# A change to a kernel

A Trainium2 kernel in Tile for eight cores. Each change is traced through the code before it is run; then its result is given, and at the end why.

## The inputs

From the reference program:

~~~python
D_MODEL = 2048
BATCH = 1
SEQ = 256
DEPTH = 2
HEAD_DIM = 128
SGU_GROUPS = 8
SGU_CHUNK = 128
SGU_WIDTH = SGU_GROUPS * HEAD_DIM
NSA_HEADS = 8
NSA_KV_GROUPS = 2
NSA_REP = NSA_HEADS // NSA_KV_GROUPS
NSA_WIDTH = NSA_HEADS * HEAD_DIM
KV_WIDTH = NSA_KV_GROUPS * HEAD_DIM
CMP_LEN = 32
CMP_STRIDE = 16
SLC_LEN = 64
SLC_TOP_N = 16
WINDOW = 512
Q_BLOCK = 128
N_BRANCH = 3
FORCE_SCORE = 1e9
EVEN_IN_WIDTH = 2 * SGU_WIDTH + NSA_WIDTH + 6 * KV_WIDTH + N_BRANCH * NSA_HEADS
EVEN_MIX_WIDTH = SGU_WIDTH + NSA_WIDTH
CONV_WIDTH = D_MODEL
CONV_K = 3
D_FF = -(-8 * D_MODEL // (3 * 256)) * 256
N_EVEN = (DEPTH + 1) // 2
N_ODD = DEPTH // 2
EPS = 1e-6
NEG = -1e30
kernel_name = 'hybrid_sgu_nsa_shortconv_trunk'
_drawn_inputs = setup_float32
def setup_float32(seed: int = 0) -> dict:
    key = jax.random.key(0)
    ks = jax.random.split(key, 24)
    nrm = lambda k, shape, fan_in: jax.random.normal(k, shape, jnp.float32) * fan_in ** -0.5
    gain = lambda k, shape: 1.0 + 0.1 * jax.random.normal(k, shape, jnp.float32)
    return {
        'x': jax.random.normal(ks[0], (BATCH, SEQ, D_MODEL), jnp.float32),
        'norm_mix': gain(ks[1], (DEPTH, D_MODEL)),
        'norm_ffn': gain(ks[2], (DEPTH, D_MODEL)),
        'norm_f': gain(ks[3], (D_MODEL,)),
        'w_in_ab': nrm(ks[4], (N_EVEN, D_MODEL, EVEN_IN_WIDTH), D_MODEL),
        'w_out_ab': nrm(ks[5], (N_EVEN, EVEN_MIX_WIDTH, D_MODEL), EVEN_MIX_WIDTH),
        'sgu_w': nrm(ks[6], (N_EVEN, SGU_GROUPS, SGU_CHUNK, SGU_CHUNK), SGU_CHUNK),
        'sgu_b': gain(ks[7], (N_EVEN, SGU_GROUPS, SGU_CHUNK)),
        'sgu_g': gain(ks[8], (N_EVEN, SGU_GROUPS, HEAD_DIM)),
        'cmp_pe_k': 0.1 * jax.random.normal(ks[9], (N_EVEN, CMP_LEN, HEAD_DIM), jnp.float32),
        'cmp_w1_k': nrm(ks[10], (N_EVEN, CMP_LEN, HEAD_DIM, HEAD_DIM), CMP_LEN * HEAD_DIM),
        'cmp_w2_k': nrm(ks[11], (N_EVEN, HEAD_DIM, HEAD_DIM), HEAD_DIM),
        'cmp_pe_v': 0.1 * jax.random.normal(ks[12], (N_EVEN, CMP_LEN, HEAD_DIM), jnp.float32),
        'cmp_w1_v': nrm(ks[13], (N_EVEN, CMP_LEN, HEAD_DIM, HEAD_DIM), CMP_LEN * HEAD_DIM),
        'cmp_w2_v': nrm(ks[14], (N_EVEN, HEAD_DIM, HEAD_DIM), HEAD_DIM),
        'w_in_c': nrm(ks[15], (N_ODD, D_MODEL, 3 * CONV_WIDTH), D_MODEL),
        'conv_w': nrm(ks[16], (N_ODD, CONV_K, CONV_WIDTH), CONV_K),
        'w_out_c': nrm(ks[17], (N_ODD, CONV_WIDTH, D_MODEL), CONV_WIDTH),
        'w_gate': nrm(ks[18], (DEPTH, D_MODEL, D_FF), D_MODEL),
        'w_up': nrm(ks[19], (DEPTH, D_MODEL, D_FF), D_MODEL),
        'w_down': nrm(ks[20], (DEPTH, D_FF, D_MODEL), D_FF),
    }
def setup_float32(seed=0):
    import zlib
    import numpy as np
    out = dict(_drawn_inputs(seed))
    spreads = {}
    factors = {'cmp_pe_k': 8.0}
    for name, (base, spread) in spreads.items():
        noise = np.random.default_rng([zlib.crc32(name.encode()), seed]).standard_normal(out[name].shape)
        drawn = base * np.exp(spread * noise) if base else spread * noise
        out[name] = __import__('jax').numpy.asarray(drawn.astype(out[name].dtype))
    for name, factor in factors.items():
        out[name] = (out[name] * factor).astype(out[name].dtype)
    return out
def setup_inputs():
    return {k: jnp.asarray(v).astype(jnp.bfloat16) for k, v in setup_float32(0).items()}
~~~

## The kernel

This version passes the check below. Parts that the changes do not touch are left out, as marked.

~~~python
import numpy as np
import ml_dtypes
import concourse.bass as bass
import concourse.tile as tile
from concourse import mybir
BF = mybir.dt.bfloat16
F32 = mybir.dt.float32
AF = mybir.ActivationFunctionType
ALU = mybir.AluOpType
AX = mybir.AxisListType
GR = [list(range(8))]
ALL = ("core_a", "core_b", "hbm")
EPS = 1e-6
FLIGHT = 1650000
NEG = -1e30
# ... lines 16 to 33 left out
def _const_bf():
    c = np.zeros((128, 704), np.float32)
    p = np.arange(128)
    c[:, 0:128] = np.eye(128)
    c[p, 128 + p % 16] = 1.0
    c[p, 176 + p % 16] = 1.0
    c[:, 192:320] = (p[None, :] <= p[:, None]).astype(np.float32)
    c[:, 320:448] = 1.0
# ... lines 42 to 73 stand in the diff
    with st:
        st.enter_context(tc.manual_schedule(engines={PE, ACT, DVE, SP}))
        keep = st.enter_context(tc.sbuf_pool(name="keep", bufs=1))
        psp = st.enter_context(tc.psum_pool(name="psp", bufs=1))
        def ps(bank, shape, dt=F32):
            return psp.tile(shape, dt, tag=f"b{bank}", name=f"ps{bank}_{nc.next_id()}")
        def sb(pool, shape, dt, name):
# ... lines 81 to 89 stand in the diff
        epsc = sb(keep, [128, 1], F32, "epsc")
        nc.gpsimd.memset(epsc[:], EPS)
        tiny = sb(keep, [128, 1], BF, "tiny")
        gfull = sb(keep, [128, 256], F32, "gfull")
        gcol = sb(keep, [128, 3, 2, 8], F32, "gcol")
        ones = sb(keep, [128, 128], F32, "ones")
        nc.vector.memset(ones[:], 1.0)
        junkw = sb(keep, [128, 512], BF, "junkw")
        nc.vector.memset(junkw[:], 0.0)
        hres = [sb(keep, [128, 256], F32, f"hres{h}") for h in range(2)]
        xres = [sb(keep, [128, 256], BF, f"xres{h}") for h in range(2)]
        wo1 = sb(keep, [128, 2, 2048], BF, "wo1")
        gw = sb(keep, [128, 16, 2, 704], BF, "gw")
        FIRST = (3, 3)
        cwf = sb(keep, [128, 2, 3], F32, "cwf")
        wd = [sb(keep, [128, 5, 2048], BF, f"wd{l}") for l in range(1)]
        wd5 = [sb(keep, [128, 2048], BF, f"wd5{l}") for l in range(1)]
        todo = []
        lm = [None]
        def after_mm(n):
            issue(n, lm[0])
# ... lines 111 to 113 left out
        def issue(n, gate=None):
            for _ in range(min(n, len(todo))):
                o, i = todo.pop(0)
                size = 2 * int(np.prod(o.shape))
                d = dma(out=o, in_=i)
                after = [gate] if gate is not None else []
                total = size
                for prev, psize in reversed(flight):
                    total += psize
                    if total > FLIGHT:
                        after.append(prev)
                        break
                flight.append((d, size))
                for g in after:
                    tc.add_manual_dep(
                        d.ins,
                        g.ins.name,
                        mybir.DependencyInfo(mybir.DependencyClass.Sync, mybir.DependencyReason.DATA),
                        reason="exchange first",
                    )
        def want_x(l, c0, c1):
            for q in range(4):
                for j, nm in enumerate(("w_gate", "w_up")):
                    todo.append(
                        (
                            gw[:, 4 * q : 4 * q + 4, j, c0:c1],
                            ins[nm][l, 512 * q : 512 * q + 512, c0:c1].rearrange("(k p) c -> p k c", p=128),
                        )
                    )
        def want_wd(l):
            for j in range(5):
                for e in range(2):
                    cs = slice(1024 * e, 1024 * e + 1024)
# ... lines 147 to 157 left out
        def keep_busy(n, bank):
            o = ps(bank, [128, 512])
            for _ in range(n):
                nc.tensor.matmul(o[:], lhsT=junkw[:, 0:128], rhs=junkw[:], start=True, stop=True)
# ... lines 162 to 175 left out
        rdiag = [sb(wk, [128, 16], F32, f"rdiag{h}") for h in range(2)]
# ... lines 177 to 179 left out
        yT = [sb(keep, [128, 2, 128], BF, f"yT{h}") for h in range(2)]
        p1 = ExitStack()
        with p1:
            P1 = p1.enter_context(tc.sbuf_pool(name="P1", bufs=1))
            a = pid % 2
            rows = [bass.ds((pid % 2) * 1024, 1024), bass.ds(((pid + 1) % 2) * 1024, 1024)]
            xt = [sb(P1, [128, 2, 1024], BF, f"xt{h}") for h in range(2)]
            g16 = [sb(P1, [8, 128], BF, f"g16{e}") for e in range(2)]
            nc.scalar.dma_start(out=cb[:], in_=cbd[:, :])
            def load_x(e):
                for h in range(2):
                    dma(out=xt[h][:, e, :], in_=x[0, 128 * h : 128 * h + 128, rows[e]])
# ... lines 192 to 197 left out
            dma(
                out=wkvb[:],
                in_=w_in[0, rows[0], bass.ds((pid // 2) * 256 + 3584, 256)].rearrange("(k p) c -> p k c", p=128),
            )
            wkva = sb(P1, [128, 8, 512], BF, "wkva")
            def load_kva(q):
                dma(
                    out=wkva[:, 4 * q : 4 * q + 4, :],
                    in_=w_in[0, bass.ds((pid % 2) * 1024 + 512 * q, 512), 3072:3584].rearrange(
# ... lines 207 to 212 left out
            pe_sb = sb(P1, [8, 2, 128], BF, "pe_sb")
            w1 = sb(P1, [128, 2, 8, 128], BF, "w1")
            w2 = sb(P1, [128, 2, 128], BF, "w2")
            lq = bass.ds((pid // 2) * 8, 8)
            for k, nm in enumerate("kv"):
                dma(out=pe_sb[:, k, :], in_=ins["cmp_pe_" + nm][0, lq, :])
            for k, nm in enumerate("kv"):
                dma(out=w1[:, k, :, :], in_=ins["cmp_w1_" + nm][0, lq, :, :].rearrange("l d e -> d l e"))
            sw = sb(P1, [128, 128], BF, "sw")
            nc.scalar.dma_start(out=sw[:], in_=ins["sgu_w"][0, 0, :, :])
            for k, nm in enumerate("kv"):
                nc.scalar.dma_start(out=w2[:, k, :], in_=ins["cmp_w2_" + nm][0, :, :])
# ... lines 225 to 227 left out
            nc.scalar.dma_start(out=sg[:], in_=ins["sgu_g"][0, :, :].to_broadcast([128, 128]))
            def wcol(name, off, w=128):
                t = sb(P1, [128, 16, w], BF, name)
                for e in range(2):
                    todo.append(
                        (
                            t[:, 8 * e : 8 * e + 8, :],
                            w_in[0, rows[e], bass.ds(pid * w + off, w)].rearrange("(k p) c -> p k c", p=128),
                        )
# ... lines 237 to 243 stand in the diff
            ):
                todo.append((g8[:, j, :], src.rearrange("(i f) -> i f", f=256)))
            cw_ = sb(P1, [128, 2, 3], BF, "cw_")
# ... lines 247 to 258 stand in the diff
                )
            keep_busy(8, 6)
            gT = sb(P1, [128, 16], F32, "gT")
# ... lines 262 to 267 stand in the diff
                nc.tensor.transpose(o[:], g16[e][:], ident[0:8, 0:8])
                nc.vector.tensor_copy(out=gT[:, 8 * e : 8 * e + 8], in_=o[:])
            def transposes(e, q0=None, later=None):
                for q in range(2) if q0 is None else (q0,):
                    for h in range(2):
                        pt = ps((0, 1, 5, 6)[nbank[0] % 4], [128, 4, 128], BF)
                        nbank[0] += 1
                        for j in range(4):
                            k = 4 * q + j
                            nc.tensor.transpose(pt[:, j, :], xt[h][:, e, 128 * k : 128 * k + 128], ident)
                        k0 = 8 * e + 4 * q
                        def evac(pt=pt, h=h, k0=k0):
                            nc.vector.tensor_tensor(
                                out=hnT[:, k0 : k0 + 4, 128 * h : 128 * h + 128],
                                in0=pt[:],
                                in1=gT[:, k0 : k0 + 4].unsqueeze(2).to_broadcast([128, 4, 128]),
                                op=ALU.mult,
# ... lines 285 to 287 left out
                        else:
                            later.append(evac)
            def squares(e):
                for h in range(2):
                    nc.scalar.activation(
                        out=junk[:], in_=xt[h][:, e, :], func=AF.Square, accum_out=ssx[:, e, h : h + 1]
                    )
            def proj(o, w, c0, nk):
                for k in range(nk):
                    nc.tensor.matmul(
                        o, lhsT=w[:, k, c0 : c0 + 128], rhs=hnT[:, k, :], start=k == 0, stop=k == nk - 1
                    )
            squares(0)
            gain(0)
            transposes(0)
# ... lines 303 to 309 stand in the diff
                nc.scalar.activation(out=tiny[:], in_=epsc[:], func=func)
            table(AF.Gelu_apprx_tanh)
            swm = sb(P1, [128, 128], BF, "swm")
# ... lines 313 to 325 stand in the diff
                            rhs=hnT[:, k, :],
                            start=k == 0 and g == 0,
                            stop=k == 7 and g == 1,
                        )
            proj_kva(0, 0)
            gain(1)
# ... lines 332 to 337 stand in the diff
            rbp = ps(7, [128, 2, 128])
            for h in range(2):
                diag = sb(P1, [128, 128], F32, f"diag{h}")
                nc.vector.tensor_scalar(
                    out=diag[:], in0=ident, scalar1=rx[:, h : h + 1], scalar2=None, op0=ALU.mult
                )
                nc.tensor.matmul(rbp[:, h, :], lhsT=ones[:], rhs=diag[:], start=True, stop=True)
            proj_kva(1, 1)
# ... lines 346 to 383 stand in the diff
            with tc.collective(replica_groups=GR, shared_outs=[every[:]], sems=1, stream="kv") as cc:
                inc = cc.remote_dma_broadcast_einops(
                    every[:],
                    msg[:].rearrange("p g s f -> p (g s) f"),
                    remote_sem=cc.sems[0],
                    rearrange="R p S f -> S p R f",
                )
                cc.wait_inc(cc.sems[0], inc, acquire=[every[:]])
            issue(1, kvgate)
            issue(len(todo))
            swTp = ps(7, [128, 128], BF)
            nc.tensor.transpose(swTp[:], swm[:], ident)
            swT = sb(P1, [128, 128], BF, "swT")
            nc.scalar.copy(out=swT[:], in_=swTp[:])
# ... lines 398 to 404 stand in the diff
                    nc.tensor.transpose(gp[:, j, b, :], g8[:, j, 128 * b : 128 * b + 128], ident[0:8, 0:8])
            nc.scalar.copy(out=gcol[:], in_=gp[:])
# ... lines 407 to 520 stand in the diff
                ptp = ps(h, [128, 2 * (h + 1) + 1, 128], BF)
                for b in range(2):
                    for kt in range(h + 1):
                        nc.tensor.transpose(
                            ptp[:, b * (h + 1) + kt, :], pr[:, b, 128 * kt : 128 * kt + 128], ident
                        )
                nc.tensor.transpose(ptp[0:15, 2 * (h + 1), :], prc[:], ident)
                pT = sb(P1, [128, 2 * (h + 1), 128], BF, f"pT{h}")
                nc.vector.tensor_copy(out=pT[:], in_=ptp[:, 0 : 2 * (h + 1), :])
                pcT = sb(P1, [15, 128], BF, f"pcT{h}")
                nc.vector.tensor_copy(out=pcT[:], in_=ptp[0:15, 2 * (h + 1), :])
                S[h].update(pT=pT, pcT=pcT)
            def out_o(h):
                pT, pcT = S[h]["pT"], S[h]["pcT"]
                op_ = ps((2, 3)[h], [128, 128])
                first = True
                for b in range(2):
                    for kt in range(h + 1):
                        nc.tensor.matmul(
                            op_[:], lhsT=vt[:, b, kt, :], rhs=pT[:, b * (h + 1) + kt, :], start=first, stop=False
                        )
                        first = False
# ... lines 543 to 557 stand in the diff
                    nc.tensor.matmul(
                        gtp[:, h, :],
                        lhsT=hnT[:, k, 128 * h : 128 * h + 128],
                        rhs=wg[:, k, :],
# ... lines 562 to 584 stand in the diff
                    for k in range(8 * e, 8 * e + 8):
                        nc.tensor.matmul(
                            vp[:, h, :],
                            lhsT=hnT[:, k, 128 * h : 128 * h + 128],
                            rhs=wv[:, k, :],
                            start=k == 0 and h == 0,
# ... lines 591 to 598 stand in the diff
                    out=vg[:, h, :], in_=vp[:, h, :], func=AF.Gelu_apprx_tanh, scale=rx[:, h : h + 1]
                )
            ssv = sb(P1, [128, 2], F32, "ssv")
            rv = sb(P1, [128, 2], F32, "rv")
            for h in range(2):
                nc.scalar.activation(
                    out=junk[:, 0:128], in_=vg[:, h, :], func=AF.Square, accum_out=ssv[:, h : h + 1]
                )
            rstd_of(rv[:], ssv[:], 128)
            up = ps(5, [128, 256])
# ... lines 609 to 639 stand in the diff
            i, b = k // 2, k % 2
            return hT[h][:, :, b, 16 * i : 16 * i + 16]
        class Chain:
            def __init__(self, h, gi_, last=False):
                self.h, self.gi, self.last = h, gi_, last
# ... lines 645 to 647 left out
            def n0(self):
                self.bank = ps(7, [128, 512])
                self.begun = True
                mm(
# ... lines 652 to 658 stand in the diff
            def evac(self, c, o):
                d = send[self.h][:, 512 * c : 512 * c + 512]
                if c % 2 == 0:
                    nc.scalar.copy(out=d, in_=o[:])
                else:
                    self.sent = nc.vector.tensor_copy(out=d, in_=o[:])
            def scatter(self, part=None):
                h = self.h
                cs = (slice(0, 2048), slice(0, 1024), slice(1024, 2048))[0 if part is None else part + 1]
                dst, src = recv[h][:, cs], send[h][:, cs]
                with tc.collective(replica_groups=GR, shared_outs=[dst], sems=1, stream=f"rs{h}{part}") as cc:
                    inc = cc.remote_dma_broadcast_einops(
                        dst, src, remote_sem=cc.sems[0], rearrange="R (S t) f -> S (R t) f"
# ... lines 672 to 674 left out
            def n1(self):
                h = self.h
                if self.bank is None:
                    self.bank = ps(6 if self.gi == 0 and h == 1 else 7, [128, 512])
                sp = self.bank
                for e in range(2):
                    for j in range(4):
                        i = 2 * j + e
                        mm(
                            sp[32 * j : 32 * j + 32, 0:256],
                            lhsT=cb[:, 128 + 32 * e : 160 + 32 * e],
# ... lines 686 to 690 left out
                if self.begun:
                    nc.scalar.activation(out=jk[h][:], in_=sp[:, 0:256], func=AF.Square, accum_out=ssq[h][:])
                    nc.vector.tensor_tensor(out=hres[h][:], in0=sp[:, 0:256], in1=gfull[:], op=ALU.mult)
                    return
                if not self.last:
                    nc.vector.tensor_tensor(out=hn[h][:], in0=self.old[:], in1=sp[:, 0:256], op=ALU.add)
                    nc.vector.tensor_tensor(out=hres[h][:], in0=self.old[:], in1=sp[:, 0:256], op=ALU.add)
                else:
                    nc.vector.tensor_tensor(out=hres[h][:], in0=hres[h][:], in1=sp[:, 0:256], op=ALU.add)
                nc.scalar.activation(out=jk[h][:], in_=hres[h][:], func=AF.Square, accum_out=ssq[h][:])
            def n2(self):
# ... lines 702 to 705 left out
                for b in range(2):
                    mm(
                        tp[:, 256 + 128 * b : 384 + 128 * b],
                        lhsT=hn[h][:, 128 * b : 128 * b + 128],
                        rhs=ident,
# ... lines 711 to 713 left out
                gate = nc.vector.tensor_tensor(
                    out=amsg[h][:].rearrange("p (b i t) -> p b i t", b=2, i=8),
                    in0=tp[:, 256:512].rearrange("p (b i t) -> p b i t", b=2, i=8),
                    in1=gcol[:, self.gi, :, :].unsqueeze(3).to_broadcast([128, 2, 8, 16]),
                    op=ALU.mult,
                )
                dst = hT[h][:].rearrange("p r b t -> p r (b t)")
                with tc.collective(replica_groups=GR, shared_outs=[dst], sems=1, stream=f"ag{h}") as cc:
                    inc = cc.remote_dma_broadcast_einops(
                        dst, amsg[h][:], remote_sem=cc.sems[0], repeat="R p f -> S p R f"
                    )
                    cc.wait_inc(cc.sems[0], inc, acquire=[dst])
                return gate
            def n3(self):
                h = self.h
                if self.last:
                    sqt = ps(1, [128, 1]) if self.begun else None
                    sq = sqt[:] if self.begun else self.bank[:, 256:257]
                    mm(sq, lhsT=m8, rhs=ssq[h][:], start=True, stop=True)
                    r = rst[h][:, 0:1]
                else:
                    sq = self.bank[:, 0:1]
                    mm(sq, lhsT=m8, rhs=ssq[h][:], start=True, stop=True)
                    r = rcol[h][:]
                if self.begun:
                    nc.scalar.activation(out=r, in_=sq, func=AF.Sqrt, scale=1.0 / 2048, bias=epsc[:])
                    nc.vector.reciprocal(out=r, in_=r)
                else:
                    nc.vector.tensor_scalar(
                        out=r, in0=sq, scalar1=1.0 / 2048, scalar2=EPS, op0=ALU.mult, op1=ALU.add
                    )
                    nc.gpsimd.tensor_tensor(out=r, in0=r, in1=nhalf[:, 0 : r.shape[1]], op=ALU.pow)
                if self.last:
                    if self.begun:
                        nc.scalar.activation(
                            out=hn[h][:, 128:256], in_=hres[h][:, 128:256], func=AF.Copy, scale=r
                        )
                        nc.vector.tensor_scalar(
                            out=hn[h][:, 0:128], in0=hres[h][:, 0:128], scalar1=r, scalar2=None, op0=ALU.mult
                        )
                    else:
                        nc.vector.scalar_tensor_tensor(
                            out=hn[h][:], in0=hres[h][:], scalar=r, in1=gfull[:], op0=ALU.mult, op1=ALU.mult
                        )
                    fin = recv[h]
                    for p in range(2):
                        cs = slice(1024 * p, 1024 * p + 1024)
                        dst = fin[:, cs]
                        with tc.collective(replica_groups=GR, shared_outs=[dst], sems=1, stream=f"out{h}{p}") as cc:
                            inc = cc.remote_dma_broadcast_einops(
# ... lines 764 to 766 left out
                                repeat="R (i t) f -> S (R t) (i f)",
                                sizes=dict(t=16),
                            )
# ... lines 770 to 776 stand in the diff
                sent = nc.scalar.copy(out=rst[h][:], in_=self.bank[:, 16:32])
                with tc.collective(replica_groups=GR, shared_outs=[rtok[h][:]], sems=1, stream=f"r{h}") as cc:
                    inc = cc.remote_dma_broadcast_einops(
                        rtok[h][:], rst[h][:], remote_sem=cc.sems[0], repeat="R p f -> S p R f"
# ... lines 781 to 793 left out
        def rb_of(h, n):
            return rtok[h][:].rearrange("p r t -> p (r t)").unsqueeze(1).to_broadcast([128, n, 128])
        def gu(h, c0, n, pg, pu, within, shared, ks=range(16)):
            for k in ks:
# ... lines 798 to 808 left out
        def gu_first(h, l, mid, within={}):
            n = FIRST[l]
            pg, pu = ps(2 * h, [128, 4, 128]), ps(2 * h + 1, [128, 4, 128])
# ... lines 812 to 815 left out
            nc.vector.tensor_tensor(out=gs, in0=pg[:, 0:n, :], in1=rb_of(h, n), op=ALU.mult)
            nc.scalar.activation(out=sl, in_=gs, func=AF.Silu)
            nc.vector.tensor_tensor(out=us, in0=pu[:, 0:n, :], in1=rb_of(h, n), op=ALU.mult)
            nc.vector.tensor_tensor(out=mid[:, 0:n, :], in0=sl, in1=us, op=ALU.mult)
            yield
        def gu_second(h, l, mid, between=None, within={}, after=None):
            n1 = FIRST[l]
            n = 5 - n1
            pg, pu = ps(2 * h, [128, 4, 128]), ps(2 * h + 1, [128, 4, 128])
# ... lines 825 to 950 left out
        def conv_mix(h):
            o0 = 2 + 128 * h
            rb2 = sb(W2, [128, 128], F32, f"rb2{h}")
# ... lines 954 to 1046 left out
~~~

## The check

Each version is built for the chip and then run in the instruction-level simulator with its race detector on. The run must end, and the outputs must be finite and agree with the reference within bounds. A version can fail by a data race, a semaphore race, a deadlock, NaN or inf, wrong values, a read of memory that it has not written, or a refusal by the build. The simulator fills memory that was never written with NaN and refuses most reads of bytes that still belong to an earlier tile. Tile gives a tile its slot at its first write; tiles of one tag take their slots in the order in which the code first writes them, while other ready work may be reordered; a deadlock over slots is found when the kernel is built.

## Change 1, to the kernel above

~~~diff
--- before.py
+++ after.py
@@ -42,32 +42,29 @@
     for i in range(8):
         c[i, 448 + 16 * i : 448 + 16 * i + 16] = 1.0
     return c.astype(ml_dtypes.bfloat16)
-def _const_f32():
-    c = np.zeros((8, 128, 432), np.float32)
+def _const_mask():
+    c = np.zeros((8, 128, 301), np.float32)
     p = np.arange(128)
     k = np.arange(256)
+    n = np.arange(15)
     for core in range(8):
         slope = 2.0 ** (-(core + 1.0))
         dist = (128 + p)[:, None] - k[None, :]
         c[core, :, 0:256] = np.where(dist >= 0, -slope * dist, NEG)
-        n = np.arange(15)
         for h in range(2):
             t = 128 * h + p
-            d = t[:, None] - (n * 16 + 15.5)[None, :]
+            d = t[:, None] - (n * 16 + 15)[None, :]
             ok = (n * 16 + 31)[None, :] <= t[:, None]
             c[core, :, 256 + 15 * h : 271 + 15 * h] = np.where(ok, -slope * d, NEG)
-        c[core, :, 286] = 1.0 if core < 4 else 0.0
-        c[core, :, 287] = 0.0 if core < 4 else 1.0
-        c[core, :, 416:432] = (p[:, None] % 16 == np.arange(16)[None, :]).astype(np.float32)
-        c[core, :, 288:416] = (p[:, None] % 16 == p[None, :] % 16).astype(np.float32)
-    return c
+        c[core, :, 286:301] = 0.5 * slope
+    return c.astype(ml_dtypes.bfloat16)
 def kernel(tc, ins, outs):
     nc = tc.nc
     out = outs[0]
     x = ins["x"]
     w_in, w_oab = ins["w_in_ab"], ins["w_out_ab"]
     cbd = nc.inline_tensor(_const_bf(), name="const_bf")
-    cfd = nc.inline_tensor(_const_f32(), name="const_f32")
+    cmd = nc.inline_tensor(_const_mask(), name="const_mask")
     pid = nc.sync.partition_id()
     from contextlib import ExitStack
     st = ExitStack()
@@ -81,9 +78,10 @@
             return pool.tile(shape, dt, name=name)
         dma = nc.sync.dma_start
         cb = sb(keep, [128, 704], BF, "cb")
-        cf = sb(keep, [128, 432], F32, "cf")
+        cm = sb(keep, [128, 301], BF, "cm")
+        m8t = sb(keep, [128, 8, 16], F32, "m8t")
         ident = cb[:, 0:128]
-        m8 = cf[:, 288:416]
+        m8 = m8t[:].rearrange("p a b -> p (a b)")
         identf = sb(keep, [128, 128], F32, "identf")
         nhalf = sb(keep, [128, 16], F32, "nhalf")
         nc.gpsimd.memset(nhalf[:], -0.5)
@@ -237,7 +235,8 @@
                     )
                 return t
             wq = wcol("wq", 2048)
-            issue(2)
+            todo.append((cm[:], cmd[bass.ds(pid, 1), :, :].rearrange("o p f -> (o p) f")))
+            issue(3)
             g8 = sb(P1, [8, 4, 256], BF, "g8")
             for j, src in enumerate(
                 [ins["norm_ffn"][0, :], ins["norm_mix"][1, :], ins["norm_ffn"][1, :], ins["norm_f"][:]]
@@ -247,12 +246,13 @@
             for b in range(2):
                 todo.append((cw_[:, b, :], ins["conv_w"][0, :, 128 * b : 128 * b + 128].rearrange("k p -> p k")))
             issue(6)
-            todo.append((cf[:], cfd[bass.ds(pid, 1), :, :].rearrange("o p f -> (o p) f")))
             wg = wcol("wg", 4608, 3)
             wv = wcol("wv", 1024)
             wu = wcol("wu", 0)
-            for j in range(2):
-                todo.append((wo1[:, j, :], w_oab[0, bass.ds(pid * 128 + 1024 * j, 128), :]))
+            for e in range(2):
+                for j in range(2):
+                    cs = slice(1024 * e, 1024 * e + 1024)
+                    todo.append((wo1[:, j, cs], w_oab[0, bass.ds(pid * 128 + 1024 * j, 128), cs]))
             for h in range(2):
                 todo.append(
                     (xres[h][:], x[0, bass.ds(pid * 16 + 128 * h, 16), :].rearrange("t (i f) -> i t f", f=256))
@@ -262,6 +262,8 @@
             junk = sb(P1, [128, 1024], BF, "junk")
             hnT = sb(P1, [128, 16, 256], BF, "hnT")
             ssx = sb(P1, [128, 2, 2], F32, "ssx")
+            ssd = sb(P1, [128, 1], F32, "ssd")
+            junkd = sb(P1, [128, 512], BF, "junkd")
             nbank = [0]
             def gain(e):
                 o = ps(7, [128, 8], BF)
@@ -303,7 +305,19 @@
             kvb = ps(2, [128, 2, 256])
             for g in range(2):
                 proj(kvb[:, g, :], wkvb, 128 * g, 8)
-            squares(1)
+            nc.scalar.activation(out=junk[:], in_=xt[0][:, 1, :], func=AF.Square, accum_out=ssx[:, 1, 0:1])
+            nc.scalar.activation(
+                out=junk[:, 0:512], in_=xt[1][:, 1, 0:512], func=AF.Square, accum_out=ssx[:, 1, 1:2]
+            )
+            nc.vector.scalar_tensor_tensor(
+                out=junkd[:],
+                in0=xt[1][:, 1, 512:1024],
+                scalar=1.0,
+                in1=xt[1][:, 1, 512:1024],
+                op0=ALU.mult,
+                op1=ALU.mult,
+                accum_out=ssd[:],
+            )
             kvraw = sb(P1, [128, 2, 256], F32, "kvraw")
             nc.scalar.copy(out=kvraw[:], in_=kvb[:])
             def table(func):
@@ -313,13 +327,14 @@
             nc.gpsimd.tensor_tensor(out=swm[:], in0=sw[:], in1=cb[:, 192:320], op=ALU.mult)
             rx = sb(P1, [128, 2], F32, "rx")
             nc.gpsimd.tensor_tensor(out=rx[:], in0=ssx[:, 0, :], in1=ssx[:, 1, :], op=ALU.add)
+            nc.gpsimd.tensor_tensor(out=rx[:, 1:2], in0=rx[:, 1:2], in1=ssd[:], op=ALU.add)
             rstd_of(rx[:], rx[:], 2048)
             rxh = sb(P1, [128, 2], F32, "rxh")
             nc.gpsimd.tensor_scalar(out=rxh[:], in0=rx[:], scalar1=0.5, scalar2=None, op0=ALU.mult)
             kva = [ps(3 + k, [128, 2, 256]) for k in range(2)]
             def proj_kva(q, kk):
-                for k in range(4 * q, 4 * q + 4):
-                    for g in range(2):
+                ks = range(4 * q, 4 * q + 4)
+                for k, g in [(k, g) for g in range(2) for k in ks] if q else [(k, g) for k in ks for g in range(2)]:
                         nc.tensor.matmul(
                             kva[kk][:, g, :],
                             lhsT=wkva[:, k, 256 * kk + 128 * g : 256 * kk + 128 * g + 128],
@@ -332,6 +347,17 @@
             transposes(1, 0)
             proj_kva(0, 1)
             proj_kva(1, 0)
+            peTp = ps(7, [128, 2, 8], BF)
+            for k in range(2):
+                nc.tensor.transpose(peTp[:, k, :], pe_sb[:, k, :], ident[0:8, 0:8])
+            kvk = sb(P1, [128, 2, 2, 33, 8], BF, "kvk")
+            for k in range(2):
+                nc.scalar.activation(
+                    out=kvk[:, k, :, 32, :],
+                    in_=peTp[:, k, :].unsqueeze(1).to_broadcast([128, 2, 8]),
+                    func=AF.Copy,
+                    scale=0.5,
+                )
             rb = sb(P1, [128, 256], F32, "rb")
             rb2 = rb[:].unsqueeze(1).to_broadcast([128, 2, 256])
             msg = sb(P1, [128, 2, 4, 322], BF, "msg")
@@ -346,38 +372,29 @@
             nc.scalar.copy(out=rb[:], in_=rbp[:].rearrange("p h t -> p (h t)"))
             nc.gpsimd.tensor_tensor(out=msg[:, :, 0, 0:256], in0=kvraw[:], in1=rb2, op=ALU.mult)
             nc.gpsimd.tensor_copy(out=msg[:, :, 1, 0:256], in_=msg[:, :, 0, 0:256])
-            peTp = ps(7, [128, 2, 8], BF)
-            for k in range(2):
-                nc.tensor.transpose(peTp[:, k, :], pe_sb[:, k, :], ident[0:8, 0:8])
-            kvk = sb(P1, [128, 2, 65, 8], BF, "kvk")
-            nc.scalar.activation(out=kvk[:, :, 64, :], in_=peTp[:], func=AF.Copy, scale=0.5)
-            pcm = ps(2, [128, 2, 65])
             later = []
             transposes(1, 1, later)
+            mp = msg[:, :, :, 256:322].rearrange("p g s (k m) -> p g s k m", k=2)
+            pcm = [ps(2 - 2 * k, [128, 2, 33]) for k in range(2)]
             for k in range(2):
-                nc.vector.tensor_tensor(
-                    out=kvk[:, k, 0:64, :].rearrange("p (g m) r -> p g (m r)", g=2),
-                    in0=kva[k][:],
-                    in1=rb2,
-                    op=ALU.mult,
-                )
+                for g in range(2):
+                    nc.vector.tensor_tensor(
+                        out=kvk[:, k, g, 0:32, :].rearrange("p m r -> p (m r)"),
+                        in0=kva[k][:, g, :],
+                        in1=rb[:],
+                        op=ALU.mult,
+                    )
                 for r in range(8):
                     nc.tensor.matmul(
-                        pcm[:, k, :], lhsT=w1[:, k, r, :], rhs=kvk[:, k, :, r], start=r == 0, stop=r == 7
-                    )
-            for s_ in range(2, 4):
-                nc.vector.tensor_copy(out=msg[:, :, s_, 0:256], in_=msg[:, :, 0, 0:256])
-            mp = msg[:, :, :, 256:322].rearrange("p g s (k m) -> p g s k m", k=2)
-            nc.scalar.copy(
-                out=mp[:, :, :, :, 32:33].rearrange("p g s k m -> p (g s) k m"),
-                in_=pcm[:, :, 64:65].unsqueeze(1).to_broadcast([128, 8, 2, 1]),
-            )
-            nc.scalar.copy(
-                out=mp[:, 0, :, :, 0:32], in_=pcm[:, :, 0:32].unsqueeze(1).to_broadcast([128, 4, 2, 32])
-            )
-            kvgate = nc.vector.tensor_copy(
-                out=mp[:, 1, :, :, 0:32], in_=pcm[:, :, 32:64].unsqueeze(1).to_broadcast([128, 4, 2, 32])
-            )
+                        pcm[k][:], lhsT=w1[:, k, r, :], rhs=kvk[:, k, :, :, r], start=r == 0, stop=r == 7
+                    )
+                src = pcm[k][:].unsqueeze(2).to_broadcast([128, 2, 4, 33])
+                if k == 0:
+                    nc.scalar.copy(out=mp[:, :, :, 0, :], in_=src)
+                else:
+                    nc.vector.tensor_copy(out=msg[:, :, 2, 0:256], in_=msg[:, :, 0, 0:256])
+                    kvgate = nc.vector.tensor_copy(out=mp[:, :, :, 1, :], in_=src)
+            nc.scalar.copy(out=msg[:, :, 3, 0:256], in_=msg[:, :, 0, 0:256])
             for f in later:
                 f()
             every = sb(P1, [128, 8, 322], BF, "every")
@@ -398,7 +415,9 @@
             qp = ps(4, [128, 256])
             proj(qp[:], wq, 0, 16)
             qT = sb(P1, [128, 256], BF, "qT")
-            nc.vector.tensor_tensor(out=qT[:], in0=qp[:], in1=rb[:], op=ALU.mult)
+            nc.vector.scalar_tensor_tensor(
+                out=qT[:], in0=qp[:], scalar=128.0 ** -0.5, in1=rb[:], op0=ALU.mult, op1=ALU.mult
+            )
             gp = ps(0, [128, 3, 2, 8], BF)
             for j in range(3):
                 for b in range(2):
@@ -407,114 +426,78 @@
             gp = ps(1, [128, 256])
             nc.tensor.matmul(gp[:], lhsT=cb[0:8, 448:576], rhs=g8[:, 3, :], start=True, stop=True)
             nc.scalar.copy(out=gfull[:], in_=gp[:])
-            ev = every[:].rearrange("p (b a) f -> p b a f", a=2)
-            t4 = sb(P1, [128, 4, 2, 33], F32, "t4")
-            nc.vector.tensor_tensor(
-                out=t4[:].rearrange("p b k m -> p b (k m)"),
-                in0=ev[:, :, 0, 256:322],
-                in1=ev[:, :, 1, 256:322],
-                op=ALU.add,
-            )
-            pec = sb(P1, [128, 2], F32, "pec")
-            nc.vector.tensor_reduce(
-                out=pec[:], in_=t4[:, :, :, 32].rearrange("p b k -> p k b"), axis=AX.X, op=ALU.add
-            )
-            h01 = sb(P1, [128, 2, 15], F32, "h01")
-            h23 = sb(P1, [128, 2, 15], F32, "h23")
-            hs = sb(P1, [128, 2, 15], F32, "hs")
-            nc.vector.tensor_tensor(out=h01[:], in0=t4[:, 0, :, 0:29:2], in1=t4[:, 1, :, 1:30:2], op=ALU.add)
-            nc.vector.tensor_tensor(out=h23[:], in0=t4[:, 2, :, 2:31:2], in1=t4[:, 3, :, 3:32:2], op=ALU.add)
-            for k in range(2):
-                nc.vector.scalar_tensor_tensor(
-                    out=hs[:, k, :], in0=h01[:, k, :], scalar=pec[:, k : k + 1], in1=h23[:, k, :], op0=ALU.add, op1=ALU.add
-                )
-            vtp = ps(1, [128, 2, 2, 128])
-            for b in range(2):
-                for h in range(2):
-                    for a_ in range(2):
-                        nc.tensor.matmul(
-                            vtp[:, b, h, :],
-                            lhsT=every[:, 4 * b + 2 + a_, 128 * h : 128 * h + 128],
-                            rhs=ident,
-                            start=a_ == 0,
-                            stop=a_ == 1,
-                        )
-            vt = sb(P1, [128, 2, 2, 128], BF, "vt")
-            nc.scalar.copy(out=vt[:], in_=vtp[:])
-            hg = sb(P1, [128, 2, 15], BF, "hg")
-            nc.scalar.activation(out=hg[:], in_=hs[:], func=AF.Gelu_apprx_tanh)
-            table(AF.Exp)
-            scale = 128.0 ** -0.5
             S = [dict() for _ in range(2)]
+            nm = sb(P1, [128, 2, 3], F32, "nm")
+            sm = sb(P1, [128, 2, 3], F32, "sm")
             def scores(h):
                 nk = 128 * (h + 1)
                 sp_ = ps(2 + h, [128, 2, nk])
-                qh = qT[:, 128 * h : 128 * h + 128]
+                nc.tensor.matmul(
+                    sp_[:],
+                    lhsT=ident,
+                    rhs=cm[:, 256 - nk : 256].unsqueeze(1).to_broadcast([128, 2, nk]),
+                    start=True,
+                    stop=False,
+                )
                 for b in range(2):
                     for a_ in range(2):
                         nc.tensor.matmul(
-                            sp_[:, b, :], lhsT=qh, rhs=every[:, 4 * b + a_, 0:nk], start=a_ == 0, stop=a_ == 1
-                        )
-                s = sb(P1, [128, 2, nk], F32, f"s{h}")
-                nc.vector.scalar_tensor_tensor(
-                    out=s[:],
-                    in0=sp_[:],
-                    scalar=scale,
-                    in1=cf[:, 256 - nk : 256].unsqueeze(1).to_broadcast([128, 2, nk]),
-                    op0=ALU.mult,
-                    op1=ALU.add,
-                )
-                mx = sb(P1, [128, 3], F32, f"mx{h}")
-                nc.vector.tensor_reduce(out=mx[:, 0:2], in_=s[:], axis=AX.X, op=ALU.max)
-                nm = sb(P1, [128, 3], F32, f"nm{h}")
-                nc.vector.tensor_scalar(
-                    out=nm[:, 0:2], in0=mx[:, 0:2], scalar1=-1e29, scalar2=-1.0, op0=ALU.max, op1=ALU.mult
-                )
-                S[h].update(s=s, mx=mx, nm=nm)
+                            sp_[:, b, :],
+                            lhsT=qT[:, 128 * h : 128 * h + 128],
+                            rhs=every[:, 4 * b + a_, 0:nk],
+                            start=False,
+                            stop=b == 1 and a_ == 1,
+                        )
+                S[h]["s"] = sp_
+            def top(h):
+                nc.vector.tensor_reduce(out=nm[:, h, 1:3], in_=S[h]["s"][:], axis=AX.X, op=ALU.max, negate=True)
             def cmp_scores(h):
                 scp = ps(4 + h, [128, 15])
-                nc.tensor.matmul(scp[:], lhsT=qT[:, 128 * h : 128 * h + 128], rhs=kcT[:], start=True, stop=True)
-                sc = sb(P1, [128, 15], F32, f"sc{h}")
-                mx, nm = S[h]["mx"], S[h]["nm"]
-                nc.vector.scalar_tensor_tensor(
-                    out=sc[:],
-                    in0=scp[:],
-                    scalar=scale,
-                    in1=cf[:, 256 + 15 * h : 271 + 15 * h],
-                    op0=ALU.mult,
-                    op1=ALU.add,
-                )
-                nc.vector.tensor_reduce(out=mx[:, 2:3], in_=sc[:], axis=AX.X, op=ALU.max)
-                nc.vector.tensor_scalar(
-                    out=nm[:, 2:3], in0=mx[:, 2:3], scalar1=-1e29, scalar2=-1.0, op0=ALU.max, op1=ALU.mult
-                )
-                S[h].update(sc=sc)
-            def softmax(h):
+                nc.tensor.matmul(
+                    scp[:], lhsT=ident, rhs=cm[:, 256 + 15 * h : 271 + 15 * h], start=True, stop=False
+                )
+                nc.tensor.matmul(scp[:], lhsT=ident, rhs=cm[:, 286:301], start=False, stop=False)
+                nc.tensor.matmul(scp[:], lhsT=qT[:, 128 * h : 128 * h + 128], rhs=kcT[:], start=False, stop=True)
+                S[h]["sc"] = scp
+            def cmp_top(h):
+                nc.vector.tensor_reduce(out=nm[:, h, 0:1], in_=S[h]["sc"][:], axis=AX.X, op=ALU.max, negate=True)
+                if h == 0:
+                    nc.vector.tensor_scalar(
+                        out=nm[:, h, 0:1], in0=nm[:, h, 0:1], scalar1=1e29, scalar2=None, op0=ALU.min
+                    )
+            def exps(h):
                 nk = 128 * (h + 1)
-                s, sc, nm = S[h]["s"], S[h]["sc"], S[h]["nm"]
                 pr = sb(P1, [128, 2, nk], BF, f"pr{h}")
-                prc = sb(P1, [128, 15], BF, f"prc{h}")
-                sm = sb(P1, [128, 3], F32, f"sm{h}")
                 for b in range(2):
                     nc.scalar.activation(
-                        out=pr[:, b, :], in_=s[:, b, :], func=AF.Exp, bias=nm[:, b : b + 1], accum_out=sm[:, b : b + 1]
-                    )
-                nc.scalar.activation(out=prc[:], in_=sc[:], func=AF.Exp, bias=nm[:, 2:3], accum_out=sm[:, 2:3])
-                cw = sb(P1, [128, 3], F32, f"cw{h}")
-                nc.vector.tensor_scalar(out=cw[:], in0=sm[:], scalar1=1e-30, scalar2=None, op0=ALU.max)
-                nc.vector.reciprocal(out=cw[:], in_=cw[:])
-                S[h].update(pr=pr, prc=prc, cw=cw)
+                        out=pr[:, b, :],
+                        in_=S[h]["s"][:, b, :],
+                        func=AF.Exp,
+                        bias=nm[:, h, 1 + b : 2 + b],
+                        accum_out=sm[:, h, 1 + b : 2 + b],
+                    )
+                S[h]["pr"] = pr
+            def cmp_exp(h):
+                prc = sb(P1, [128, 15], BF, f"prc{h}")
+                nc.scalar.activation(
+                    out=prc[:], in_=S[h]["sc"][:], func=AF.Exp, bias=nm[:, h, 0:1], accum_out=sm[:, h, 0:1]
+                )
+                S[h]["prc"] = prc
             def weigh(h):
-                pr, prc, cw = S[h]["pr"], S[h]["prc"], S[h]["cw"]
+                pr, prc = S[h]["pr"], S[h]["prc"]
                 cg = sb(P1, [128, 3], F32, f"cg{h}")
-                nc.vector.tensor_tensor(out=cg[:, 0:2], in0=cw[:, 0:2], in1=gate[:, h, 1:3], op=ALU.mult)
-                nc.vector.tensor_tensor(out=cg[:, 2:3], in0=cw[:, 2:3], in1=gate[:, h, 0:1], op=ALU.mult)
+                if h == 0:
+                    nc.vector.tensor_scalar(out=cg[:], in0=sm[:, h, :], scalar1=1e-30, scalar2=None, op0=ALU.max)
+                nc.vector.reciprocal(out=cg[:], in_=cg[:] if h == 0 else sm[:, h, :])
+                nc.vector.scalar_tensor_tensor(
+                    out=cg[:], in0=cg[:], scalar=1e30, in1=gate[:, h, :], op0=ALU.min, op1=ALU.mult
+                )
                 for b in range(2):
                     nc.vector.tensor_scalar(
-                        out=pr[:, b, :], in0=pr[:, b, :], scalar1=cg[:, b : b + 1], scalar2=None, op0=ALU.mult
+                        out=pr[:, b, :], in0=pr[:, b, :], scalar1=cg[:, 1 + b : 2 + b], scalar2=None, op0=ALU.mult
                     )
                 nc.vector.tensor_scalar(
-                    out=prc[:], in0=prc[:], scalar1=cg[:, 2:3], scalar2=None, op0=ALU.mult
+                    out=prc[:], in0=prc[:], scalar1=cg[:, 0:1], scalar2=None, op0=ALU.mult
                 )
             def out_t(h):
                 pr, prc = S[h]["pr"], S[h]["prc"]
@@ -543,15 +526,35 @@
                 nc.tensor.matmul(op_[:], lhsT=vc[:], rhs=pcT[:], start=False, stop=True)
                 nc.vector.tensor_copy(out=yT[h][:, 1, :], in_=op_[:])
             scores(0)
+            hsp = ps(0, [128, 2, 15])
+            for b in range(4):
+                for a_ in range(2):
+                    e = every[:, 2 * b + a_, 256:322].rearrange("p (k m) -> p k m", k=2)
+                    nc.tensor.matmul(
+                        hsp[:], lhsT=ident, rhs=e[:, :, b : b + 29 : 2], start=b == 0 and a_ == 0, stop=False
+                    )
+                    nc.tensor.matmul(
+                        hsp[:],
+                        lhsT=ident,
+                        rhs=e[:, :, 32:33].to_broadcast([128, 2, 15]),
+                        start=False,
+                        stop=b == 3 and a_ == 1,
+                    )
+            top(0)
+            hg = sb(P1, [128, 2, 15], BF, "hg")
+            nc.scalar.activation(out=hg[:], in_=hsp[:], func=AF.Gelu_apprx_tanh)
+            table(AF.Exp)
             scores(1)
             kcp = ps(7, [128, 15])
             nc.tensor.matmul(kcp[:], lhsT=w2[:, 0, :], rhs=hg[:, 0, :], start=True, stop=True)
             kcT = sb(P1, [128, 15], BF, "kcT")
-            nc.scalar.copy(out=kcT[:], in_=kcp[:])
+            nc.vector.tensor_copy(out=kcT[:], in_=kcp[:])
             vcp = ps(0, [15, 128])
             nc.tensor.matmul(vcp[:], lhsT=hg[:, 1, :], rhs=w2[:, 1, :], start=True, stop=True)
+            cmp_scores(0)
+            cmp_scores(1)
+            top(1)
             vc = sb(P1, [15, 128], BF, "vc")
-            nc.scalar.copy(out=vc[:], in_=vcp[:])
             gtp = ps(6, [128, 2, 3])
             for h in range(2):
                 for k in range(16):
@@ -562,23 +565,39 @@
                         start=k == 0,
                         stop=k == 15,
                     )
-            cmp_scores(0)
-            cmp_scores(1)
-            nc.gpsimd.tensor_copy(out=cwf[:], in_=cw_[:])
+            cmp_top(0)
+            cmp_top(1)
+            nc.vector.tensor_copy(out=vc[:], in_=vcp[:])
+            exps(0)
+            cmp_exp(0)
             gate = sb(P1, [128, 2, 3], F32, "gate")
             for h in range(2):
                 nc.scalar.activation(
                     out=gate[:, h, :], in_=gtp[:, h, :], func=AF.Tanh, scale=rxh[:, h : h + 1]
                 )
+            exps(1)
+            cmp_exp(1)
+            table(AF.Gelu_apprx_tanh)
             nc.vector.tensor_scalar(
                 out=gate[:], in0=gate[:], scalar1=0.5, scalar2=0.5, op0=ALU.mult, op1=ALU.add
             )
-            softmax(0)
             weigh(0)
-            softmax(1)
+            vtp = ps(1, [128, 2, 2, 128])
+            for b in range(2):
+                for h in range(2):
+                    for a_ in range(2):
+                        nc.tensor.matmul(
+                            vtp[:, b, h, :],
+                            lhsT=every[:, 4 * b + 2 + a_, 128 * h : 128 * h + 128],
+                            rhs=ident,
+                            start=a_ == 0,
+                            stop=a_ == 1,
+                        )
+            vt = sb(P1, [128, 2, 2, 128], BF, "vt")
+            nc.vector.tensor_copy(out=vt[:], in_=vtp[:])
+            nc.gpsimd.tensor_copy(out=cwf[:], in_=cw_[:])
+            nc.gpsimd.tensor_copy(out=m8t[:], in_=cb[:, 128:144].unsqueeze(1).to_broadcast([128, 8, 16]))
             weigh(1)
-            table(AF.Gelu_apprx_tanh)
-            keep_busy(3, 7)
             vp = ps(6, [128, 2, 128])
             def values(e):
                 for h in range(2):
@@ -591,8 +610,8 @@
                             stop=k == 15 and h == 1,
                         )
             values(0)
-            keep_busy(2, 7)
             values(1)
+            out_t(0)
             vg = sb(P1, [128, 2, 128], F32, "vg")
             for h in range(2):
                 nc.scalar.activation(
@@ -609,31 +628,31 @@
             def proj_u(e):
                 for k in range(8 * e, 8 * e + 8):
                     nc.tensor.matmul(up[:], lhsT=wu[:, k, :], rhs=hnT[:, k, :], start=k == 0, stop=k == 15)
+            out_t(1)
             proj_u(0)
-            out_t(0)
-            out_t(1)
+            proj_u(1)
+            out_o(0)
+            out_o(1)
             sgp = ps(4, [128, 2, 128])
             for h in range(2):
                 nc.tensor.matmul(sgp[:, h, :], lhsT=cb[0:1, 320:448], rhs=sbias[:], start=h == 0, stop=False)
-            proj_u(1)
             ub = sb(P1, [128, 256], F32, "ub")
             uT = sb(P1, [128, 256], BF, "uT")
-            nc.vector.tensor_tensor(out=ub[:], in0=up[:], in1=rb[:], op=ALU.mult)
-            nc.scalar.activation(out=uT[:], in_=ub[:], func=AF.Gelu_apprx_tanh)
             vn = [sb(P1, [128, 128], BF, f"vn{h}") for h in range(2)]
             for h in range(2):
                 nc.vector.scalar_tensor_tensor(
                     out=vn[h][:], in0=vg[:, h, :], scalar=rv[:, h : h + 1], in1=sg[:], op0=ALU.mult, op1=ALU.mult
                 )
-            out_o(0)
-            out_o(1)
+                nc.tensor.matmul(sgp[:, h, :], lhsT=vn[h][:], rhs=swT[:], start=False, stop=h == 1)
             for h in range(2):
-                nc.tensor.matmul(sgp[:, h, :], lhsT=vn[h][:], rhs=swT[:], start=False, stop=h == 1)
-            keep_busy(2, 7)
+                hs_ = slice(128 * h, 128 * h + 128)
+                nc.vector.tensor_tensor(out=ub[:, hs_], in0=up[:, hs_], in1=rb[:, hs_], op=ALU.mult)
+                nc.scalar.activation(out=uT[:, hs_], in_=ub[:, hs_], func=AF.Gelu_apprx_tanh)
             for h in range(2):
                 nc.vector.tensor_tensor(
                     out=yT[h][:, 0, :], in0=sgp[:, h, :], in1=uT[:, 128 * h : 128 * h + 128], op=ALU.mult
                 )
+            keep_busy(2, 7)
         W2 = st.enter_context(tc.sbuf_pool(name="W2", bufs=1, reuse_waits="tile"))
         wd.append(sb(W2, [128, 5, 2048], BF, "wd1"))
         def rhs_of(h, k):
@@ -652,7 +671,7 @@
                     self.bank[:, 0:256], lhsT=identf[:], rhs=hres[self.h][:], start=True, stop=False
                 )
             def chunk(self, c, stat, mov, n):
-                o = ps((4, 5, 0, 1, 2, 3)[(4 * self.h + c) % 6] if self.gi == 0 else 4 + c % 3, [128, 512])
+                o = ps((0, 1, 2, 3, 5, 4)[(4 * self.h + c) % 6] if self.gi == 0 else 4 + c % 3, [128, 512])
                 for j in range(n):
                     mm(o[:], lhsT=stat(j), rhs=mov(j, c), start=j == 0, stop=j == n - 1)
                 self.evac(c, o)
@@ -770,7 +789,7 @@
                             cc.wait_inc(cc.sems[0], inc, acquire=[dst])
                         nc.sync.dma_start(out=out[0, 128 * h : 128 * h + 128, cs], in_=dst)
                     return
-                nc.vector.tensor_scalar(out=rdiag[h][:], in0=cf[:, 416:432], scalar1=r, scalar2=0.125, op0=ALU.mult, op1=ALU.mult)
+                nc.vector.tensor_scalar(out=rdiag[h][:], in0=cb[:, 128:144], scalar1=r, scalar2=0.125, op0=ALU.mult, op1=ALU.mult)
             def n4(self):
                 h = self.h
                 mm(self.bank[:, 16:32], lhsT=ones[:], rhs=rdiag[h][:], start=True, stop=True)
~~~

### Trace

1. Hunks, in order.
 - `_const_mask` replaces `_const_f32`: bf16, [8,128,301]; columns 0:256, 256:286, 286:301.
 - `cm` and `m8t` replace `cf` in `keep`.
 - The `cm` DMA joins `todo` after `wq`, with `issue(3)`; the `cf` entry goes; `wo1` is loaded in four pieces.
 - `ssd` and `junkd` are new; part of `squares(1)` moves to VectorE; `rx[:, 1:2]` receives `ssd`.
 - `proj_kva` changes loop order for `q=1`.
 - `peTp` (bank 7) moves earlier; `kvk` becomes [128,2,2,33,8].
 - `pcm` splits over banks 2 and 0; the `msg` fills are redistributed.
 - `qT` takes the scale; scores and masks accumulate in banks 2, 3, 4, 5; `hsp` is in bank 0.
 - Softmax, gate, `vtp` (bank 1), `out_t`, `out_o` and `sgp` are reordered.
 - `chunk` changes its bank list; `rdiag` reads `cb`.

2. Mask values. Is bf16 exact enough? `dist` lies within ±255 where it matters and is an integer of at most 8 bits; the slopes are powers of two, so the products are exact. The compressed bias was `-slope * (t - 16n - 15.5)`. It is now `-slope * (t - 16n - 15)`, with integers up to 240, plus `0.5 * slope` from columns 286:301, added by a second identity matmul. The sum is the same. NEG rounds to about -1e30, which is finite. The identity product multiplies zeros by finite values only, so no NaN arises. For h=0, `256 - nk` is 128 and gives p-k'; for h=1 it is 0 and gives 128+p-k, as before.

3. `m8t` and `rdiag`. `c[p, 128 + p % 16] = 1.0` makes `cb[:, 128:144]` equal to the old columns 416:432. `m8t` repeats it eight times, so m8[p,16a+b] is 1 where p%16==b, which is the old 288:416. The writer is `nc.gpsimd.tensor_copy(out=m8t[:], ...)`, SBUF to SBUF, and it stands before the first printed reader in `n3`. `cb` is loaded by the ScalarE DMA. A remaining use of `cf` in omitted lines would be a name error; the printed uses are all replaced.

4. DMA list. `wq` adds two entries, `cm` a third, and `issue(3)` takes all three; `issue(6)` then takes four `g8` and two `cw_` entries. `issue(1, kvgate)` now gates the first `wg` part instead of `cf`. Could `cm` be missing at `scores(0)`? Its DMA writes the tile, and the traced dependency makes PE wait. The `wo1` pieces have shapes [128,1024] on both sides and cover 0:2048 for j=0 and 1.

5. Sum of squares. `xt[0][:,1,:]` goes wholly to `ssx[:,1,0:1]`; `xt[1]` columns 0:512 go to `ssx[:,1,1:2]` and 512:1024 to `ssd`. `rx` is first ssx0+ssx1, and then `rx[:, 1:2]` gains `ssd`, before `rstd_of`. All 2048 columns are counted once. The accumulator is F32 and only the discarded `junkd` is bf16. Both SBUF inputs start at partition 0, so the VectorE quadrant hazard does not arise. That `accum_out` adds for this instruction is the builder's behaviour, which the Trainium skill does not state for this instruction; this is a residual risk.

6. `proj_kva`. q=0 keeps k outer: (0,0) has `start`, and (0,1) finds cleared bits and overwrites. For q=1 the order is g=0 k=4..7, then g=1 k=4..7; the last is k=7, g=1 with `stop`. Every term appears once. Per the Trainium skill's PSUM page, a matmul without the first flag adds where the bit is set, so both halves accumulate.

7. `kvk` and `pcm`. The position term is written to `kvk[:, k, :, 32, :]`, [128,2,8], from `peTp`, broadcast over g. DVE fills 0:32 for g=0 and 1, so each slot of the 33 is written before the matmul reads `kvk[:, k, :, :, r]` (2x33 columns). Is bank 0 free for `pcm[1]`? `transposes(0)` uses 0,1,5,6; `transposes(1, 0)` uses 0,1 with immediate evacuation; `transposes(1, 1, later)` uses 5,6. The deferred evacuations therefore hold only 5 and 6. Bank 2 held `kvb`, copied to `kvraw` earlier. `peTp` follows `gain(1)` in bank 7 and is released by two ScalarE copies that stand before the `rb` copy; `rbp` comes after. No cycle.

8. `msg`. `mp[:, :, :, k, :]` is [128,2,4,33], matching `src`; columns 256:322 are complete after k=0 (ScalarE) and k=1 (VectorE). Slots 0 and 1 come from GpSimd, 2 from VectorE, 3 from ScalarE. All precede the broadcast, which reads all of `msg`. GpSimd touches `kvraw` and `rb` in SBUF, never PSUM.

9. `hsp`. Old: t4[0] columns 0:29:2, t4[1] 1:30:2, t4[2] 2:31:2, t4[3] 3:32:2, plus column 32 over all b. New: `b : b + 29 : 2` gives 15 columns for b=0 (0..28), b=1 (1..29), b=2 (2..30) and b=3 (3..31), over both a_, plus `e[:, :, 32:33]` broadcast. The first matmul covers the full [128,2,15] with `start`. Equal.

10. Scores. For h=1 the mask matmul writes 512 fp32 columns, exactly one bank. The four q·k matmuls follow with `start=False` onto set bits. `qT` carries 128^-0.5, so all old `scale` factors are accounted for. `top` writes the negated maxima to `nm[:, h, 1:3]`. For h=0 and t<31 the compressed maximum is -1e30; negated and clamped to 1e29, exp(-9e29)=0, the sum is 0, raised to 1e-30, reciprocal 1e30, and 0 times that is 0. For h=1, t is at least 128, so a valid entry always exists. The main scores always include the diagonal.

11. Branch indexes. `sm` and `nm` index 0 is compressed, 1 and 2 are b. `cg` is multiplied by `gate[:, h, :]` whole; formerly b used gate 1:3 and compressed used gate 0. `pr[:, b]` takes `cg[1+b]`, `prc` takes `cg[0]`. Consistent. `reciprocal` for h=1 reads `sm`, so `cg` is not read unwritten.

12. Deadlock under the fixed engine order. PE: scores(0) b2, hsp b0, scores(1) b3, kcp b7, vcp b0, compressed b4 and b5, gtp b6, vtp b1, vp b6, ptp(0) b0, ptp(1) b1, up b5, op b2 and b3, sgp b4. DVE: top(0), kcT, top(1), cmp_top, vc, gate, weigh(0), vt, weigh(1), out_t copies, out_o copies, vn, ub, yT. ACT: hg, exps(0), cmp_exp(0), tanh, exps(1), cmp_exp(1), vg, uT. vcp waits for hg, whose input hsp is earlier on PE. kcT waits for kcp, and top(0) ahead of it needs only scores(0). vp waits for the tanh pair, which need exps(0), itself needing cmp_top. ptp(0) waits for vc and weigh(0); ptp(1) for vt and weigh(1). up waits for cmp_exp(1). sgp waits for cmp_exp(0). Each wait points to something earlier, so no cycle closes.

13. `sgp` and the tail. The bias matmul has `start` for h=0 only; h=1 finds cleared bits and overwrites; the `vn` matmuls add. `ub` halves cover 0:256 before `uT` halves. The moved `keep_busy(2, 7)` has no reader.

14. `chunk` banks. h=0 gives 0,1,2,3; h=1 gives 5,4,0,1. These held ptp, op, up and sgp, all read by printed DVE lines before. For `self.gi == 0`, banks 6 and 7 stay with `n1`.

15. Weighing. Space shrinks: `cf` at 1728 bytes becomes 602+512, and `t4`, `s0`, `s1` go against `junkd`'s 1024. No fault was found. The riskiest new access is `pcm[1]` in bank 0 amid deferred transposes; the bank expression `(0, 1, 5, 6)[nbank[0] % 4]` closes it, since the deferred tiles fall on 5 and 6. Remaining doubt lies in `accum_out` on the VectorE square and unseen uses of `cf`. The forecast is that the version passes.

Verdict before the run: it passes the check (chance of passing: 87 in 100).

### Result

The version passed the check.

## Why change 1 passed

A near version deadlocked:

~~~text
concourse.bass_interp.DeadlockException: Deadlock detected!
Tile ps6_383_384 (needed by I-398, InstMatmult from kernel.py::388) is waiting for a slot of tag 'b6' of pool 'psp' (bufs=1); all of that tag's slots are held by ps6_375_376.
If the tiles on a line above must be live at the same time, raise bufs= for their tag or give some of them another tag.
Core 0, ins I-399, InstMatmult from kernel.py::388 deadlocked waiting for instruction I-398, InstMatmult from kernel.py::388 to start in instruction I-399
Core 0, ins I-400, InstMatmult from kernel.py::388 deadlocked waiting for instruction I-399, InstMatmult from kernel.py::388 to start in instruction I-400
[cut]
~~~

From that version to this one:

~~~diff
--- before.py
+++ after.py
@@ -376,5 +376,5 @@
             transposes(1, 1, later)
             mp = msg[:, :, :, 256:322].rearrange("p g s (k m) -> p g s k m", k=2)
-            pcm = [ps(2 + 4 * k, [128, 2, 33]) for k in range(2)]
+            pcm = [ps(2 - 2 * k, [128, 2, 33]) for k in range(2)]
             for k in range(2):
                 for g in range(2):
~~~

The tightest place is the second tile of `pcm = [ps(2 - 2 * k, [128, 2, 33]) for k in range(2)]`. It is taken while two transposed tiles still await evacuation. `transposes(0)` draws four banks from `(0, 1, 5, 6)[nbank[0] % 4]`, `transposes(1, 0)` draws 0 and 1, and `transposes(1, 1, later)` draws 5 and 6. The last two are emptied only at `for f in later:`, after `kvgate`, which reads `pcm[1]`.

The near version wrote `2 + 4 * k`, which puts `pcm[1]` in bank 6. Its message says `ps6_383_384`, needed by a matmul, waits for tag `b6` held by `ps6_375_376`. It places that matmul at line 388, which by the numbering of the hunk is the matmul that writes `pcm[k][:]`, so the waiter is `pcm[1]`. The holder is the second deferred transpose, the last tile of bank 6 written before it. The evacuation that would free bank 6 follows `kvgate` on VectorE, and `kvgate` needs the blocked matmuls: a cycle under `manual_schedule`, with `bufs=1`. That the tag's one slot was still held comes from the message.

With `2 - 2 * k` the tile lands in bank 0, whose transposes from `transposes(1, 0)` are evacuated by earlier DVE work, so nothing later has to run first. The rest of the change passed in the simulator.

On a chip. No chip run of this version is shown, and a pass in the simulator leaves that open.

The trace in hindsight. Step 7 decided it: it found that the deferred evacuations hold banks 5 and 6, and step 15 named the same access. The account needs no other cause.

Two steps have false details. Step 12: "exps(0), itself needing cmp_top" is wrong. `exps(0)` takes its bias from `nm[:, h, 1 + b : 2 + b]`, written by `top(0)`; it is `cmp_exp(0)` that reads `nm[:, h, 0:1]` from `cmp_top(0)`. Step 13: "`ub` halves cover 0:256 before `uT` halves" is wrong; one loop writes `ub` half 0, `uT` half 0, `ub` half 1, `uT` half 1.

The pass settles the doubt over `accum_out` on VectorE, for the simulator only, and the one over unseen uses of `cf`. Step 7 inferred the immediate evacuation, whose call lies in left-out lines.

To carry over. When a PSUM tile takes a tag while evacuations of earlier tiles are postponed, list the tags those postponed tiles hold, and, if the new tile takes one of them with `bufs=1`, check that no instruction ahead of the evacuations on their engine depends on the new tile.
